# A change to a kernel

A Trainium2 kernel in raw Bass. Each change is traced through the code before it is run; then its result is given, and at the end why.

## The inputs

From the reference program:

~~~python
D_MODEL = 1024
BATCH = 1
SEQ = 512
DEPTH = 1
D_A = D_MODEL
K_A = 3
D_B = D_MODEL
K_B = 31
N_MEM = 256
N_HEADS = 4
HEAD_DIM = D_MODEL // N_HEADS
D_ATT = N_HEADS * HEAD_DIM
N_BRANCH = 3
D_FF = 2816
K_F = 3
EPS = 1e-6
IN_SPLITS = (3 * D_A, 3 * D_A + 2 * D_B, 3 * D_A + 2 * D_B + D_ATT)
D_IN = 3 * D_A + 2 * D_B + D_ATT + N_BRANCH * D_MODEL
N_MIXERS = 4
NEG = -1e30
BIG = 1e30
T5_BUCKETS = 32
T5_MAX_DIST = 128
ATTN_HEADS = 16
HEAD_DIM_2 = D_MODEL // ATTN_HEADS
KV_HEADS = 4
GQA = ATTN_HEADS // KV_HEADS
Q_BLOCK = 128
SWA_WINDOW = 128
RWKV_HEAD = 64
RWKV_HEADS = D_MODEL // RWKV_HEAD
RWKV_LORA_W = 64
RWKV_LORA_A = 64
RWKV_GN_EPS = 64e-5
NSA_CMP_LEN = 32
NSA_CMP_STRIDE = 16
NSA_CMP_HIDDEN = 128
NSA_SEL_LEN = 64
NSA_TOPK = 16
NSA_WINDOW = 512
NSA_SEL_QCHUNK = 64
LRU_WIDTH = 1280
LRU_BLOCKS = 16
LRU_BLOCK = LRU_WIDTH // LRU_BLOCKS
LRU_C = 8.0
CONV_WIDTH = 4
_drawn_inputs = setup_inputs
def setup_inputs(seed=0):
    out = dict(first_inputs(seed))
    for name, value in second_inputs(seed + 1).items():
        if name != "x":
            out[name + "_2"] = value
    return out
def setup_inputs(seed=0):
    import zlib
    import numpy as np
    out = dict(_drawn_inputs(seed))
    spreads = {}
    factors = {'norm_mix_g': 2.859,
     'norm_mem_g': 8.0,
     'b_gate': 8.0,
     'conv_b_bias': 4.177,
     'ln_b_g': 7.733,
     'ln_b_b': 8.0,
     'norm_ffn_g': 4.333,
     'norm_final_g': 2.913,
     'norm_g_2': 5.023,
     'a_sinks_2': 33.825}
    for name, (base, spread) in spreads.items():
        noise = np.random.default_rng([zlib.crc32(name.encode()), seed]).standard_normal(out[name].shape)
        drawn = base * np.exp(spread * noise) if base else spread * noise
        out[name] = __import__('jax').numpy.asarray(drawn.astype(out[name].dtype))
    for name, factor in factors.items():
        out[name] = (out[name] * factor).astype(out[name].dtype)
    return out
~~~

## The kernel

This version passes the check below. Parts that the changes do not touch are left out, as marked.

~~~python
from contextlib import ExitStack
import concourse.bass as bass
from concourse import mybir
F32 = mybir.dt.float32
F32R = mybir.dt.float32r
ALU = mybir.AluOpType
ACT = mybir.ActivationFunctionType
AX_X = mybir.AxisListType.X
P = 128
SEQ = 512
D = 1024
KT = D // P
MEM = 256
TAPS = 31
F_TILES = 22
HEADS_A, HEADS_B, KV_B = 4, 16, 4
WINDOW = 128
EPS = 1e-6
NEG = -1e30
UNIT = KT * P
SLOTS = 4
R_KV = 0
R_LONG = 4
R_Q = 8
R_SHORT = 10
R_MIX_A = 16
R_MIX_C = 20
R_MIX_B = 24
R_OUT = 28
R_UP = 30
R_DOWN = 41
R_QKV = 47
R_Z = 50
R_LAST = 52
ROUNDS = 54
DOWN_SKIPS = 4
X_TILES = (6, 7, 9, 10, 11, 13, 14, 15)
CONV_LONG = (5, 4)
CONV_Q = 5
CONV_SHORT = (6, 0, 2, 6, 0, 4)
CONV_A = 5
CONV_ENDS = 3
LN_MEAN = 4
LN_CENTRE = {5: (0, 1), 6: (2, 3), 7: (4, 5), 8: (6, 7)}
LN_TOTAL = 9
LN_ROOT = 10
LN_TILES = {11: (0, 1), 12: (2, 3), 13: (4, 5), 14: (6, 7)}
Z_BANK = 3
PARAMS = {}
# ... lines 50 to 55 left out
N_PARAMS = _at
N_MEM, N_X, N_LN, N_FFN, N_FINAL, N_LAST = range(6)
def build(nc, weights, x, mem, params, consts, table, onehot, out):
    with ExitStack() as ctx:
        base = 16512
        top = [0]
        def sb(name, shape, dt, kb=None):
            n = 4
            for v in shape[1:]:
                n *= v
            if kb is None:
                at = TEMPS + top[0]
                top[0] += (n + 31) // 32 * 32
            else:
                at = int(kb * 1024)
            return nc.alloc_sbuf_tensor_at(name, shape, dt, offset=base + at)
        TEMPS = 185 * 1024
        def sem(name):
            return ctx.enter_context(nc.semaphore(name))
# ... lines 75 to 97 left out
        f_high = sb("f_high", [P, F_TILES, SEQ], F32R, 97)
        f_low = sb("f_low", [P, F_TILES, SEQ], F32R, 141)
        x2 = sb("x2", [P, KT, SEQ], F32, 48)
        bias = sb("bias", [P, HEADS_B, 2 * P], F32, 64)
        y_res = sb("y_res", [P, KT, SEQ], F32, 80)
        xn_high = sb("xn_high", [P, KT, SEQ], F32R, 97)
        xn_low = sb("xn_low", [P, KT, SEQ], F32R, 113)
        q2 = sb("q2", [P, KT, SEQ], F32, 129)
        k2 = sb("k2", [P, 2, SEQ], F32, 145)
        v2 = sb("v2", [P, 4, 2 * P], F32, 149)
        z = sb("z", [P, KT, SEQ], F32, 153)
        o2 = sb("o2", [P, KT, SEQ], F32, 48)
        o2_high = sb("o2_high", [P, KT, SEQ], F32R, 129)
        o2_low = sb("o2_low", [P, KT, SEQ], F32R, 48)
        x3 = sb("x3", [P, KT, SEQ], F32, 97)
        result = sb("result", [P, KT, SEQ], F32, 153)
        probs = sb("probs", [P, 4, 2 * P], F32, 177)
        probs_t = sb("probs_t", [P, 2, SEQ], F32, 181)
# ... lines 116 to 121 left out
        convs = sb("convs", [P, 2, SEQ], F32)
        conv_acc, conv_sum = convs[:, 0, :], convs[:, 1, :]
        sw_probs_t.append(convs)
        part = sb("part", [P, 2, SEQ], F32)
        square = sb("square", [P, 2, SEQ], F32)
        sum_sq = sb("sum_sq", [P, SEQ], F32)
        stat_col = sb("stat_col", [P, 8], F32)
        root_col = sb("root_col", [P, 8], F32)
# ... lines 130 to 132 left out
        gain2 = sb("gain2", [P, KT], F32)
# ... lines 134 to 137 left out
        mean = conv_sum
        sum_gained = conv_sum
        ffn_y = [gate[:, 0, :], gate[:, 1, :], conv_acc, conv_sum]
        strip = sb("strip", [HEADS_B, 3 * P], F32, 64)
        table_sb = sb("table_sb", [32, HEADS_B], F32, 66)
        onehot_sb = sb("onehot_sb", [32, 3 * P], F32, 68)
        neg_sb = sb("neg_sb", [HEADS_B, 3 * P], F32, 70)
        ones, ident = ones_sb[:, :], ident_sb[:, :]
        def col(name, j):
            return par[:, bass.ds(j + PARAMS[name], 1)]
        acc = ctx.enter_context(nc.psum_tensor("acc", [P, SLOTS, SEQ], F32))
        side = ctx.enter_context(nc.psum_tensor("side", [P, 4, SEQ], F32))
        strip_dram = nc.dram_tensor("strip_dram", [HEADS_B, 3 * P], F32, kind="Internal")
        rows_dram = nc.dram_tensor("rows_dram", [P, HEADS_B * 3 * P], F32, kind="Internal")
# ... lines 152 to 154 left out
        unit_done = sem("unit_done")
        taken = [sem(f"result_taken{s}") for s in range(SLOTS)]
# ... lines 157 to 169 left out
        scaled = sem("scaled")
        act_high = sem("act_high")
        act_low = sem("act_low")
# ... lines 173 to 203 left out
        ffn_low = sem("ffn_low")
        tables_landed = sem("tables_landed")
        strip_done = sem("strip_done")
        strip_ready = sem("strip_ready")
        strip_stored = sem("strip_stored")
        bias_landed = sem("bias_landed")
        gain2_done = sem("gain2_done")
# ... lines 211 to 214 left out
        second_step = sem("second_step")
        root2_done = sem("root2_done")
        rstd2_ready = sem("rstd2_ready")
        y_ready = sem("y_ready")
        sw_scores = sem("sw_scores")
        sw_step = sem("sw_step")
        sw_minus = sem("sw_minus")
# ... lines 222 to 235 left out
        stored = sem("stored")
        def uses(m, s):
            if not isinstance(m, int) or m < R_QKV:
                return m
            if m < R_LAST:
                return m - DOWN_SKIPS
            return R_Z - DOWN_SKIPS + m - R_LAST + (KT if s == Z_BANK else 0)
        def at_least(eng, s, n):
            if not isinstance(n, int) or n > 0:
                eng.wait_ge(s, n)
        def older(step):
            return sum(1 for t in range(step) if t % 8 >= 2)
        GATE_EARLY = {10: 0, 11: 1, 12: 2, 13: 3}
        def take_window(act, it):
            p, n = it // 4, it % 4
            act.wait_ge(sw_pv, it + 1)
            act.activation(o2[:, 4 * p:4 * p + 4, n * P:(n + 1) * P],
                           acc[:, 2, :].rearrange("p (r c) -> p r c", r=4), ACT.Copy).then_inc(sw_out, 1)
        block = ctx.enter_context(nc.Block())
        @block.sync
# ... lines 256 to 271 left out
        def _(pool):
            pool.memset(long_u[:, :, 0:1], 0.0).then_inc(pads_set, 1)
            pool.memset(conv_sum, 0.0).then_inc(pads_set, 1)
            pool.wait_ge(ln_low, KT)
            pool.dma_start(x1[:, :, :], x).then_inc(x_again, 16)
            pool.wait_ge(unit_done, 4 * R_DOWN)
            pool.dma_start(table_sb[:, :], table).then_inc(tables_landed, 16)
            pool.dma_start(onehot_sb[:, :], onehot[0:32, :]).then_inc(tables_landed, 16)
            pool.dma_start(neg_sb[:, :], onehot[32:48, :]).then_inc(tables_landed, 16)
            pool.wait_ge(strip_ready, 1)
            pool.dma_start(strip_dram[:, :], strip[:, :]).then_inc(strip_stored, 16)
            pool.wait_ge(strip_stored, 16)
            row = HEADS_B * 3 * P
            pool.dma_start(rows_dram[:, :], bass.AP(strip_dram, 0, [[0, P], [1, row]])).then_inc(strip_stored, 16)
            pool.wait_ge(strip_stored, 32)
            toeplitz = bass.AP(rows_dram, P - 1, [[row - 1, P], [3 * P, HEADS_B], [1, 2 * P]])
            pool.dma_start(bias[:, :, :], toeplitz).then_inc(bias_landed, 16)
            pool.wait_ge(bias_landed, 16)
        @block.scalar
        def _(act):
            def round_high(m, s):
                if isinstance(m, int) and m >= ROUNDS:
                    return
                act.wait_ge(landed[s], 16 * m + 16)
                at_least(act, unit_done, 4 * m + (s - 3))
                act.activation(w_high[:, s, :], raw[s][:, :], ACT.Copy).then_inc(weight_high, 1)
            def ahead(m, s):
                round_high(m + (s + 2) // 4, (s + 2) % 4)
            def squares(norm, k, src, width, *waits):
                n = KT * norm + k
                for w in waits:
                    act.wait_ge(*w)
                at_least(act, square_added, n - 1)
                act.activation(square[:, k % 2, 0:width], src, ACT.Square).then_inc(squared, 1)
            def root(norm, n=SEQ // P):
                act.wait_ge(recip_done, norm + 1)
                act.activation(root_col[:, 0:n], stat_col[:, 0:n], ACT.Sqrt).then_inc(root_done, 1)
            def high_tiles(first, high, width):
                for k in range(KT):
                    act.wait_ge(scaled, first + k + 1)
                    act.activation(high[:, k, :], part[:, k % 2, 0:width], ACT.Copy).then_inc(act_high, 1)
            def gate_of(m, half, bias_col=None):
                act.wait_ge(unit_done, 4 * m + (2 * half + 1))
                at_least(act, taken[2 * half + 1], m)
                act.activation(gate[:, half, :], acc[:, 2 * half, :], ACT.Sigmoid,
                               bias=0.0 if bias_col is None else bias_col).then_inc(taken[2 * half], 1)
            def x_high(k):
                act.wait_ge(scaled, KT + k + 1)
                act.activation(h_high[:, k, :], part[:, k % 2, :], ACT.Copy).then_inc(act_high, 1)
            act.dma_start(ones, consts[:, 0:P]).then_inc(par_landed, 16)
            act.dma_start(ident, consts[:, P:2 * P]).then_inc(par_landed, 16)
# ... lines 323 to 395 left out
            def mix_round(m, first, branch, extra=None):
                for s in range(SLOTS):
                    ahead(m, s)
                    if s % 2 == 1:
                        gate_of(m, s // 2, col("gate_b", 2 * m + (s // 2 - 2 * first + KT * branch)))
                    if extra:
                        extra(m, s)
            def merge_high(m, s):
                if s % 2 == 1:
                    j = 2 * m + (s // 2 - 2 * R_MIX_B)
                    act.wait_ge(merge_done, j + (KT + 1))
                    act.activation(m_high[:, j, :], merged[:, j, :], ACT.Copy).then_inc(merged_high, 1)
# ... lines 408 to 426 left out
            def residual_round(m, first, norm, src):
                for s in range(SLOTS):
                    ahead(m, s)
                    n = 4 * m + (s - 4 * first)
                    act.wait_ge(taken[s], uses(first, s) + 1 + (m - first))
                    at_least(act, square_added, n + (KT * norm - 1))
                    act.activation(square[:, s % 2, :], src[:, n, :], ACT.Square).then_inc(squared, 1)
# ... lines 434 to 437 left out
            def up_round(m):
                for s in range(SLOTS):
# ... lines 440 to 442 left out
                    w = 3 * j + (3 * F_TILES * (s % 2) + 2)
                    act.wait_ge(unit_done, 4 * m + (s + 1))
                    at_least(act, ffn_mul, 2 * m + (half - 2 * R_UP - 1))
                    act.activation(ffn_y[s], acc[:, s, :], ACT.Copy, scale=col("ffn_w", w)).then_inc(ffn_first, 1)
                    if s % 2 == 1:
                        act.wait_ge(taken[s - 1], m + 1)
                        act.activation(ffn_y[s - 1], ffn_y[s - 1], ACT.Silu).then_inc(ffn_silu, 1)
                        act.wait_ge(ffn_mul, j + 1)
                        act.activation(f_high[:, j, :], part[:, half, :], ACT.Copy).then_inc(ffn_high, 1)
            up_round(R_UP)
            with act.Fori(R_UP + 1, R_DOWN) as m:
                up_round(m)
            def down_body(i):
                for e in range(12):
                    m, s, n = 3 * i + (R_DOWN + e // 4), e % 4, 4 * i + e // 3
                    ahead(m, s)
                    if e % 3 == 2:
                        act.wait_ge(taken[e // 3], i + (R_DOWN + 1))
                        at_least(act, square_added, n + (KT * N_FINAL - 1))
                        act.activation(square[:, e // 3 % 2, :], x2[:, n, :], ACT.Square).then_inc(squared, 1)
                        at_least(act, gained_added, n - 1)
                        act.activation(gate[:, e // 3 % 2, :], x2[:, n, :], ACT.Square, scale=col("g_final", n))\
                           .then_inc(gained_squared, 1)
            for i in range(2):
                down_body(i)
            act.wait_ge(second_step, 2)
            act.activation(root_col[:, 4:8], stat_col[:, 4:8], ACT.Sqrt, scale=float(D)).then_inc(root2_done, 1)
            root(N_FINAL)
            high_tiles(3 * KT, xn_high, SEQ)
            for m in range(R_QKV, R_QKV + 2):
                for s in range(SLOTS):
                    ahead(m, s)
                    act.wait_ge(unit_done, 4 * m + s + 1)
                    act.activation(q2[:, 4 * (m - R_QKV) + s, :], acc[:, s, :], ACT.Copy, scale=1.0 / 8)\
                       .then_inc(taken[s], 1)
            m = R_QKV + 2
            for s in range(SLOTS):
                ahead(m, s)
                if s == 2:
                    continue
                act.wait_ge(unit_done, 4 * m + s + 1)
                if s < 2:
                    act.activation(k2[:, s, :], acc[:, s, :], ACT.Copy).then_inc(taken[s], 1)
                else:
                    for t in range(2):
                        act.activation(v2[:, 2 * t:2 * t + 2, :],
                                       acc[:, 2 + t, :].rearrange("p (a c) -> p a c", a=2), ACT.Copy)\
                           .then_inc(taken[2 + t], 1)
            def exps(step):
                lo = 0 if step % 8 >= 2 else P
                pr, sm = sw_probs[step % 3], sw_small[step % 3]
                act.wait_ge(sw_minus, step + 1)
                act.wait_ge(sw_step, 6 * step + 6)
                for r in range(4):
                    act.activation(pr[:, r, lo:], pr[:, r, lo:], ACT.Exp, bias=sm[:, 0, r:r + 1],
                                   accum_out=sm[:, 1, r:r + 1]).then_inc(sw_exp, 1)
                act.activation(sm[:, 2, :], sm[:, 2, :], ACT.Exp).then_inc(sw_exp, 1)
            def silus(tiles):
                for k in tiles:
                    act.activation(z[:, k, :], z[:, k, :], ACT.Silu).then_inc(z_silu, 1)
            for step in range(3):
                exps(step)
            for step in range(2 * KT):
# ... lines 506 to 508 left out
                at_least(act, sw_pv, (step - 3) // 2 + 1)
                act.activation(sw_probs_t[step % 3][:, 1, :], acc[:, 1, :], ACT.Copy).then_inc(sw_turned_act, 1)
                if step % 2 == 0 and step:
                    take_window(act, step // 2 - 1)
                if step + 3 < 2 * KT:
                    exps(step + 3)
                if step % 2 == 1:
                    j = step // 2
                    act.wait_ge(unit_done, 4 * R_Z + j + 1)
                    act.activation(z[:, j, :], acc[:, Z_BANK, :], ACT.Copy).then_inc(taken[Z_BANK], 1)
                    act.wait_ge(taken[Z_BANK], uses(R_Z, 0) + j + 1)
                if step == min(GATE_EARLY) - 1:
                    silus(range(4))
                if step in GATE_EARLY:
                    k = GATE_EARLY[step]
                    act.wait_ge(gated, k + 1)
                    act.activation(o2_high[:, k, :], part[:, k % 2, :], ACT.Copy).then_inc(gated_high, 1)
            take_window(act, KT - 1)
            silus(range(4, KT))
            for k in range(4, KT):
                act.wait_ge(gated, k + 1)
                act.activation(o2_high[:, k, :], part[:, k % 2, :], ACT.Copy).then_inc(gated_high, 1)
            for m in range(R_LAST, ROUNDS):
                residual_round(m, R_LAST, N_LAST, x3)
            root(N_LAST)
        @block.tensor
        def _(pe):
            def product(m, s, moving, width=SEQ, blocks=range(KT), bank=None, first=True, last=True,
                        used=None, ready=None, skip=0, ends=True):
                bank = s if bank is None else bank
                pe.wait_ge(weight_low, 4 * m + (s + 1))
                if first:
                    at_least(pe, taken[bank], uses(m, bank) if used is None else used)
                for b, k in enumerate(blocks):
                    if ready:
                        pe.wait_ge(ready[0], ready[1] + k + 1)
                    for w, v in ((w_high, 0), (w_high, 1), (w_low, 0)):
                        mm = pe.matmul(acc[:, bank, 0:width], w[:, s, (skip + b) * P:(skip + b + 1) * P],
                                       moving[v][:, k, :], start=first and b == 0 and w is w_high and v == 0,
                                       stop=last and b == len(blocks) - 1 and w is w_low)
                if ends:
                    mm.then_inc(unit_done, 1)
            def two(m, s, moving, ready, width=SEQ):
                for i in range(2):
                    pe.wait_ge(weight_low, 4 * m + (s + i + 1))
                    at_least(pe, taken[s + i], uses(m, s + i))
                for k in range(KT):
                    pe.wait_ge(ready[0], ready[1] + k + 1)
                    for i in range(2):
                        for w, v in ((w_high, 0), (w_high, 1), (w_low, 0)):
                            mm = pe.matmul(acc[:, s + i, 0:width], w[:, s + i, k * P:(k + 1) * P],
                                           moving[v][:, k, :], start=k == 0 and w is w_high and v == 0,
                                           stop=k == KT - 1 and w is w_low)
                        if k == KT - 1:
                            mm.then_inc(unit_done, 1)
# ... lines 564 to 576 left out
            def total(norm, width):
                pe.wait_ge(square_added, KT * (norm + 1))
                for t in range(width // P):
                    mm = pe.matmul(side[:, 3, t:t + 1], sum_sq[:, t * P:(t + 1) * P], ones[:, 0:1],
                                   start=True, stop=True)
                mm.then_inc(stat_done, 1)
            def spread(norm, width):
                pe.wait_ge(root_done, norm + 1)
                for t in range(width // P):
                    mm = pe.matmul(side[:, 3, t * P:(t + 1) * P], root_col[:, t:t + 1].broadcast_to((P, P)), ident,
                                   start=True, stop=True)
                mm.then_inc(rstd_ready, 1)
# ... lines 589 to 644 left out
            def mix_round(m, moving):
                for s in range(SLOTS):
                    product(m, s, h if s % 2 == 0 else moving)
# ... lines 648 to 680 left out
            def down_body(i):
                for e in range(12):
                    m, s = 3 * i + (R_DOWN + e // 4), e % 4
                    blocks = (range(0, 8), range(8, 15), range(15, 22))[e % 3]
                    if e < 3:
                        pe.wait_ge(ffn_low, blocks[-1] + 1)
                    product(m, s, (f_high, f_low), blocks=blocks, bank=e // 3, first=e % 3 == 0,
                            last=e % 3 == 2, used=i + R_DOWN)
            down_body(0)
            pe.wait_ge(tables_landed, 48)
            pe.matmul(side[0:HEADS_B, 2, 0:3 * P], table_sb[:, :], onehot_sb[:, :], start=True, stop=True)\
              .then_inc(strip_done, 1)
            down_body(1)
            total(N_FINAL, SEQ)
            pe.wait_ge(gained_added, KT)
            for t in range(SEQ // P):
                mm = pe.matmul(side[:, 2, t:t + 1], sum_gained[:, t * P:(t + 1) * P], ones[:, 0:1],
                               start=True, stop=True)
            mm.then_inc(gained_stat, 1)
            pe.wait_ge(root2_done, 1)
            for t in range(SEQ // P):
                mm = pe.matmul(side[:, 2, t * P:(t + 1) * P], root_col[:, 4 + t:5 + t].broadcast_to((P, P)), ident,
                               start=True, stop=True)
            mm.then_inc(rstd2_ready, 1)
            xn = (xn_high, xn_low)
            two(R_QKV, 0, xn, (act_low, 3 * KT))
            spread(N_FINAL, SEQ)
            for s in range(2, SLOTS):
                product(R_QKV, s, xn)
            for s in range(SLOTS):
                product(R_QKV + 1, s, xn)
            for s in range(2):
                product(R_QKV + 2, s, xn)
            rows(R_QKV + 2, 2, xn, 4)
            def window_of(step):
                g, n = 2 * (step // 8) + step % 2, step % 8 // 2
                return g, g // 2, 64 * (g % 2), n, (0, 1) if n else (1,)
            def scores(step):
                g, p, at, n, blocks = window_of(step)
                at_least(pe, sw_step, 6 * (step - 2) + 4)
                for r in range(4):
                    mm = pe.matmul(side[:, 2 * (step % 2) + r // 2, MEM * (r % 2) + P * blocks[0]:MEM * (r % 2) + MEM],
                                   q2[at:at + 64, 4 * p + r, n * P:(n + 1) * P],
                                   k2[at:at + 64, p, (n - 1 + blocks[0]) * P:(n + 1) * P], start=True, stop=True)
                mm.then_inc(sw_scores, 1)
            def turn(step):
                blocks = window_of(step)[4]
                pe.wait_ge(sw_ready, step + 1)
                at_least(pe, sw_turned_act, step)
                at_least(pe, sw_turned_dve, older(step))
                for b in blocks:
                    for r in range(4):
                        mm = pe.transpose(acc[:, b, r * P:(r + 1) * P], sw_probs[step % 3][:, r, b * P:(b + 1) * P],
                                          ident)
                mm.then_inc(sw_turned, 1)
            def outputs(it):
                step = 2 * it
                n, blocks = window_of(step)[3:]
                pe.wait_ge(sw_turned_act, step + 2)
                at_least(pe, sw_turned_dve, older(step + 2))
                at_least(pe, sw_out, it)
                for b in blocks:
                    for e in range(2):
                        g, _, at = window_of(step + e)[:3]
                        mm = pe.matmul(acc[at:at + 64, 2, :], v2[:, n - 1 + b, g * 64:(g + 1) * 64],
                                       sw_probs_t[(step + e) % 3][:, b, :], start=b == blocks[0], stop=b == 1)
                mm.then_inc(sw_pv, 1)
            for s in range(SLOTS):
                pe.wait_ge(taken[s], uses(R_Z, s))
            for step in range(3):
                scores(step)
            for step in range(2 * KT):
                turn(step)
# ... lines 754 to 770 left out
        def _(dve):
            def take_low(m, s):
                if isinstance(m, int) and m >= ROUNDS:
                    return
                dve.wait_ge(weight_high, 4 * m + (s + 1))
                dve.tensor_tensor(w_low[:, s, :], raw[s][:, :], w_high[:, s, :].bitcast(F32), ALU.subtract)\
                   .then_inc(weight_low, 1)
            def ahead(m, s):
                take_low(m + (s + 2) // 4, (s + 2) % 4)
            def clear_sum(n):
                dve.memset(sum_sq[:, :], 0.0).then_inc(sum_cleared, 1)
            def add_square(norm, k, slot, width=SEQ):
                n = k + KT * norm
                dve.wait_ge(squared, n + 1)
                at_least(dve, square_added, n)
                dve.wait_ge(sum_cleared, norm + 1)
                dve.tensor_tensor(sum_sq[:, 0:width], sum_sq[:, 0:width], square[:, slot, 0:width], ALU.add)\
                   .then_inc(square_added, 1)
            def mean_square(norm, width):
                n = width // P
                dve.wait_ge(stat_done, norm + 1)
                dve.tensor_scalar(stat_col[:, 0:n], side[:, 3, 0:n], 1.0 / D, EPS, ALU.mult, ALU.add)\
                   .then_inc(stat_read, 1)
                dve.wait_ge(stat_read, norm + 1)
                dve.reciprocal(stat_col[:, 0:n], stat_col[:, 0:n]).then_inc(recip_done, 1)
                clear_sum(norm + 1)
            def scale_tile(first, k, src, gain, width):
                dve.scalar_tensor_tensor(part[:, k % 2, 0:width], src, col(gain, k), side[:, 3, 0:width],
                                         ALU.mult, ALU.mult).then_inc(scaled, 1)
            def low_tile(first, k, high, low, width):
                dve.wait_ge(act_high, first + k + 1)
                dve.tensor_tensor(low[:, k, :], part[:, k % 2, 0:width], high[:, k, :].bitcast(F32), ALU.subtract)\
                   .then_inc(act_low, 1)
            def scale_all(norm, first, src, gain, high, low, width):
                dve.wait_ge(rstd_ready, norm + 1)
                for k in range(KT):
                    at_least(dve, act_low, first + k - 1)
                    scale_tile(first, k, src[:, k, :], gain, width)
                    if k:
                        low_tile(first, k - 1, high, low, width)
                low_tile(first, KT - 1, high, low, width)
# ... lines 812 to 857 left out
            def conv_by(n, at=[0]):
                for _ in range(n):
                    conv(at[0] // steps, [at[0] % steps])
                    at[0] += 1
# ... lines 862 to 956 left out
            def conv_part(m, s):
                conv_by(CONV_A)
# ... lines 959 to 989 left out
            def merge_low(m, s):
                if s % 2 == 1:
                    j = 2 * m + (s // 2 - 2 * R_MIX_B)
                    dve.wait_ge(merged_high, j + 1)
                    dve.tensor_tensor(m_low[:, j, :], merged[:, j, :], m_high[:, j, :].bitcast(F32), ALU.subtract)\
                       .then_inc(merged_low, 1)
# ... lines 996 to 998 left out
            def residual_round(m, first, norm, dst, src):
                for s in range(SLOTS):
                    ahead(m, s)
                    n = 4 * m + (s - 4 * first)
                    dve.wait_ge(unit_done, 4 * m + (s + 1))
                    dve.tensor_tensor(dst[:, n, :], acc[:, s, :], src[:, n, :], ALU.add).then_inc(taken[s], 1)
                    add_square(norm, n, s % 2)
# ... lines 1006 to 1009 left out
            def up_round(m):
                for s in range(SLOTS):
# ... lines 1012 to 1017 left out
                    dve.scalar_tensor_tensor(y[:, 1:SEQ], acc[:, s, 0:SEQ - 1], col("ffn_w", w + 1), y[:, 1:SEQ],
                                             ALU.mult, ALU.add).then_inc(ffn_step, 1)
                    dve.wait_ge(ffn_step, 4 * m + (s + 1 - 4 * R_UP))
                    dve.scalar_tensor_tensor(y[:, 2:SEQ], acc[:, s, 0:SEQ - 2], col("ffn_w", w), y[:, 2:SEQ],
                                             ALU.mult, ALU.add).then_inc(taken[s], 1)
                    if s % 2 == 1:
                        dve.wait_ge(taken[s], m + 1)
                        dve.wait_ge(ffn_silu, j + 1)
                        at_least(dve, ffn_low, j - 1)
                        dve.tensor_tensor(part[:, half, :], ffn_y[s - 1], y, ALU.mult).then_inc(ffn_mul, 1)
                        dve.wait_ge(ffn_high, j + 1)
                        dve.tensor_tensor(f_low[:, j, :], part[:, half, :], f_high[:, j, :].bitcast(F32),
                                          ALU.subtract).then_inc(ffn_low, 1)
            up_round(R_UP)
            with dve.Fori(R_UP + 1, R_DOWN) as m:
                up_round(m)
            def down_body(i):
                for e in range(12):
                    m, s, n = 3 * i + (R_DOWN + e // 4), e % 4, 4 * i + e // 3
                    ahead(m, s)
                    if e % 3 == 2:
                        dve.wait_ge(unit_done, 4 * m + (s + 1))
                        dve.tensor_tensor(x2[:, n, :], acc[:, e // 3, :], x1[:, n, :], ALU.add)\
                           .then_inc(taken[e // 3], 1)
                        add_square(N_FINAL, n, e // 3 % 2)
                        dve.wait_ge(gained_squared, n + 1)
                        at_least(dve, gained_added, n)
                        dve.tensor_tensor(sum_gained, sum_gained, gate[:, e // 3 % 2, :], ALU.add)\
                           .then_inc(gained_added, 1)
            dve.wait_ge(ffn_mul, F_TILES)
            dve.memset(sum_gained, 0.0).then_inc(gained_cleared, 1)
            dve.wait_ge(gained_cleared, 1)
            g_final = par[:, PARAMS["g_final"]:PARAMS["g_final"] + KT]
            g_second = par[:, PARAMS["g_second"]:PARAMS["g_second"] + KT]
            dve.tensor_tensor(gain2[:, :], g_final, g_second, ALU.mult).then_inc(gain2_done, 1)
            down_body(0)
            dve.wait_ge(strip_done, 1)
            dve.tensor_tensor(strip[:, :], side[0:HEADS_B, 2, 0:3 * P], neg_sb[:, :], ALU.add).then_inc(strip_ready, 1)
            down_body(1)
            dve.wait_ge(stat_done, N_FINAL + 1)
            dve.tensor_scalar(stat_col[:, 0:4], side[:, 3, 0:4], 1.0 / D, EPS, ALU.mult, ALU.add)\
               .then_inc(stat_read, 1)
            dve.wait_ge(stat_read, N_FINAL + 1)
            dve.wait_ge(gained_stat, 1)
            dve.scalar_tensor_tensor(stat_col[:, 4:8], stat_col[:, 0:4], EPS * D, side[:, 2, 0:4],
                                     ALU.mult, ALU.add).then_inc(second_step, 1)
            dve.wait_ge(second_step, 1)
            dve.reciprocal(stat_col[:, 4:8], stat_col[:, 4:8]).then_inc(second_step, 1)
            dve.reciprocal(stat_col[:, 0:4], stat_col[:, 0:4]).then_inc(recip_done, 1)
            clear_sum(N_FINAL + 1)
            dve.wait_ge(gain2_done, 1)
            dve.wait_ge(rstd2_ready, 1)
            for k in range(KT):
                at_least(dve, act_low, 3 * KT + k - 1)
                dve.scalar_tensor_tensor(part[:, k % 2, :], x2[:, k, :], gain2[:, k:k + 1], side[:, 2, :],
                                         ALU.mult, ALU.mult).then_inc(scaled, 1)
                if k:
                    low_tile(3 * KT, k - 1, xn_high, xn_low, SEQ)
            low_tile(3 * KT, KT - 1, xn_high, xn_low, SEQ)
            for m in range(R_QKV, R_Z):
                for s in range(SLOTS):
                    ahead(m, s)
                    k = 4 * (m - R_QKV) + s
                    if k == 0:
                        continue
                    if k == 1:
                        dve.wait_ge(rstd_ready, N_FINAL + 1)
                    if k <= KT:
                        k -= 1
                        dve.scalar_tensor_tensor(y_res[:, k, :], x2[:, k, :], col("g_final", k), side[:, 3, :],
                                                 ALU.mult, ALU.mult).then_inc(y_ready, 1)
            dve.wait_ge(bias_landed, 16)
            def biased(step):
                g, n = 2 * (step // 8) + step % 2, step % 8 // 2
                lo = 0 if n else P
                pr, sm = sw_probs[step % 3], sw_small[step % 3]
                dve.wait_ge(sw_scores, step + 1)
                at_least(dve, sw_turned, step - 2)
                for r in range(4):
                    at = MEM * (r % 2)
                    dve.tensor_tensor_reduce(pr[:, r, lo:], side[:, 2 * (step % 2) + r // 2, at + lo:at + MEM],
                                             bias[:, 4 * g + r, lo:], 1.0, NEG, ALU.add, ALU.max,
                                             sm[:, 3, r:r + 1]).then_inc(sw_step, 1)
                dve.wait_ge(sw_step, 6 * step + 4)
                sink = par[:, PARAMS["sinks"] + 4 * g:PARAMS["sinks"] + 4 * g + 4]
                dve.tensor_tensor(sm[:, 5, :], sm[:, 3, :], sink, ALU.max).then_inc(sw_step, 1)
                dve.wait_ge(sw_step, 6 * step + 5)
                dve.tensor_scalar(sm[:, 0, :], sm[:, 5, :], -1.0, None, ALU.mult).then_inc(sw_minus, 1)
                dve.tensor_tensor(sm[:, 2, :], sink, sm[:, 5, :], ALU.subtract).then_inc(sw_step, 1)
            def normalised(step):
                lo = 0 if step % 8 >= 2 else P
                pr, sm = sw_probs[step % 3], sw_small[step % 3]
                dve.wait_ge(sw_exp, 5 * step + 5)
                dve.tensor_tensor(sm[:, 4, :], sm[:, 1, :], sm[:, 2, :], ALU.add).then_inc(sw_sum, 1)
                dve.wait_ge(sw_sum, step + 1)
                dve.reciprocal(sm[:, 4, :], sm[:, 4, :]).then_inc(sw_recip, 1)
                dve.wait_ge(sw_recip, step + 1)
                dve.tensor_tensor(pr[:, :, lo:], pr[:, :, lo:],
                                  sm[:, 4, :].unsqueeze(2).broadcast_to((P, 4, 2 * P - lo)), ALU.mult)\
                   .then_inc(sw_ready, 1)
            def gate_tile(k):
                dve.wait_ge(z_silu, k + 1)
                dve.wait_ge(sw_out, 4 * (k // 4) + 4)
                at_least(dve, gated_low, k - 1)
                dve.tensor_tensor(part[:, k % 2, :], o2[:, k, :], z[:, k, :], ALU.mult).then_inc(gated, 1)
            def gated_low_of(k):
                dve.wait_ge(gated_high, k + 1)
                dve.tensor_tensor(o2_low[:, k, :], part[:, k % 2, :], o2_high[:, k, :].bitcast(F32), ALU.subtract)\
                   .then_inc(gated_low, 1)
            biased(0)
            biased(1)
            normalised(0)
            biased(2)
            for step in range(2 * KT):
                if step % 2 == 0:
                    ahead(R_Z + step // 8, step // 2 % 4)
                if step % 8 >= 2:
                    dve.wait_ge(sw_turned, step + 1)
                    at_least(dve, sw_pv, (step - 3) // 2 + 1)
                    dve.tensor_copy(sw_probs_t[step % 3][:, 0, :], acc[:, 0, :]).then_inc(sw_turned_dve, 1)
                if step + 1 < 2 * KT:
                    normalised(step + 1)
# ... lines 1140 to 1142 left out
                    gate_tile(GATE_EARLY[step])
                if step + 3 < 2 * KT:
                    biased(step + 3)
            for k in range(4, KT):
                gate_tile(k)
                if k > 4:
                    gated_low_of(k - 1)
# ... lines 1150 to 1154 left out
            for k in range(KT):
                dve.scalar_tensor_tensor(result[:, k, :], x3[:, k, :], col("g_last", k), side[:, 3, :],
                                         ALU.mult, ALU.mult).then_inc(result_ready, 1)
def distance_columns():
    import numpy as np
# ... lines 1160 to 1170 left out
def kernel(**inputs):
# ... lines 1172 to 1175 left out
    def units(w):
        n = w.shape[1] // P
        return w.reshape(KT, P, n, P).transpose(2, 1, 0, 3).reshape(n, P, UNIT)
    def pairs(u, v):
        return np.stack([u, v], 1).reshape(-1, P, UNIT)
# ... lines 1181 to 1201 left out
    def channels(t):
        return np.ascontiguousarray(t.reshape(-1, KT, P).transpose(2, 1, 0))
    def cols(t):
        t = np.atleast_2d(t)
        return t.reshape(t.shape[0], -1, P).transpose(2, 1, 0).reshape(P, -1)
# ... lines 1207 to 1222 left out
    args = [nc.dram_tensor(n, v.shape, mybir.dt.from_np(v.dtype), kind="ExternalInput").ap()
            for n, v in arrays.items()]
    out = nc.dram_tensor("out", (P, KT, SEQ), F32, kind="ExternalOutput").ap()
# ... lines 1226 to 1230 left out
~~~

## The check

Each version is built for the chip and then run in the instruction-level simulator with its race detector on. The run must end, and the outputs must be finite and agree with the reference within bounds. A version can fail by a data race, a semaphore race, a deadlock, NaN or inf, wrong values, a read of memory that it has not written, or a refusal by the build. The simulator fills memory that was never written with NaN and refuses most reads of bytes that still belong to an earlier tile.

## Change 1, to the kernel above

~~~diff
--- before.py
+++ after.py
@@ -98,10 +98,10 @@
         f_high = sb("f_high", [P, F_TILES, SEQ], F32R, 97)
         f_low = sb("f_low", [P, F_TILES, SEQ], F32R, 141)
         x2 = sb("x2", [P, KT, SEQ], F32, 48)
-        bias = sb("bias", [P, HEADS_B, 2 * P], F32, 64)
-        y_res = sb("y_res", [P, KT, SEQ], F32, 80)
-        xn_high = sb("xn_high", [P, KT, SEQ], F32R, 97)
-        xn_low = sb("xn_low", [P, KT, SEQ], F32R, 113)
+        bias = sb("bias", [P, HEADS_B, 2 * P], F32, 113)
+        y_res = sb("y_res", [P, KT, SEQ], F32, 97)
+        xn_high = sb("xn_high", [P, KT, SEQ], F32R, 80)
+        xn_low = sb("xn_low", [P, KT, SEQ], F32R, 64)
         q2 = sb("q2", [P, KT, SEQ], F32, 129)
         k2 = sb("k2", [P, 2, SEQ], F32, 145)
         v2 = sb("v2", [P, 4, 2 * P], F32, 149)
@@ -109,7 +109,7 @@
         o2 = sb("o2", [P, KT, SEQ], F32, 48)
         o2_high = sb("o2_high", [P, KT, SEQ], F32R, 129)
         o2_low = sb("o2_low", [P, KT, SEQ], F32R, 48)
-        x3 = sb("x3", [P, KT, SEQ], F32, 97)
+        x3 = sb("x3", [P, KT, SEQ], F32, 80)
         result = sb("result", [P, KT, SEQ], F32, 153)
         probs = sb("probs", [P, 4, 2 * P], F32, 177)
         probs_t = sb("probs_t", [P, 2, SEQ], F32, 181)
@@ -138,10 +138,11 @@
         mean = conv_sum
         sum_gained = conv_sum
         ffn_y = [gate[:, 0, :], gate[:, 1, :], conv_acc, conv_sum]
-        strip = sb("strip", [HEADS_B, 3 * P], F32, 64)
-        table_sb = sb("table_sb", [32, HEADS_B], F32, 66)
-        onehot_sb = sb("onehot_sb", [32, 3 * P], F32, 68)
-        neg_sb = sb("neg_sb", [HEADS_B, 3 * P], F32, 70)
+        strip = part[0:HEADS_B, 0, 0:3 * P]
+        neg_sb = part[0:HEADS_B, 1, 0:3 * P]
+        onehot_sb = convs[0:32, 0, 0:3 * P]
+        table_sb = convs[0:32, 0, 3 * P:3 * P + HEADS_B]
+        rstd2 = square[:, 0, :]
         ones, ident = ones_sb[:, :], ident_sb[:, :]
         def col(name, j):
             return par[:, bass.ds(j + PARAMS[name], 1)]
@@ -215,6 +216,7 @@
         second_step = sem("second_step")
         root2_done = sem("root2_done")
         rstd2_ready = sem("rstd2_ready")
+        rstd2_kept = sem("rstd2_kept")
         y_ready = sem("y_ready")
         sw_scores = sem("sw_scores")
         sw_step = sem("sw_step")
@@ -274,17 +276,18 @@
             pool.memset(conv_sum, 0.0).then_inc(pads_set, 1)
             pool.wait_ge(ln_low, KT)
             pool.dma_start(x1[:, :, :], x).then_inc(x_again, 16)
-            pool.wait_ge(unit_done, 4 * R_DOWN)
-            pool.dma_start(table_sb[:, :], table).then_inc(tables_landed, 16)
-            pool.dma_start(onehot_sb[:, :], onehot[0:32, :]).then_inc(tables_landed, 16)
-            pool.dma_start(neg_sb[:, :], onehot[32:48, :]).then_inc(tables_landed, 16)
+            pool.wait_ge(ffn_low, F_TILES)
+            pool.dma_start(table_sb, table).then_inc(tables_landed, 16)
+            pool.dma_start(onehot_sb, onehot[0:32, :]).then_inc(tables_landed, 16)
+            pool.dma_start(neg_sb, onehot[32:48, :]).then_inc(tables_landed, 16)
             pool.wait_ge(strip_ready, 1)
-            pool.dma_start(strip_dram[:, :], strip[:, :]).then_inc(strip_stored, 16)
+            pool.dma_start(strip_dram[:, :], strip).then_inc(strip_stored, 16)
             pool.wait_ge(strip_stored, 16)
             row = HEADS_B * 3 * P
             pool.dma_start(rows_dram[:, :], bass.AP(strip_dram, 0, [[0, P], [1, row]])).then_inc(strip_stored, 16)
             pool.wait_ge(strip_stored, 32)
             toeplitz = bass.AP(rows_dram, P - 1, [[row - 1, P], [3 * P, HEADS_B], [1, 2 * P]])
+            pool.wait_ge(unit_done, 4 * R_QKV)
             pool.dma_start(bias[:, :, :], toeplitz).then_inc(bias_landed, 16)
             pool.wait_ge(bias_landed, 16)
         @block.scalar
@@ -463,31 +466,26 @@
                         at_least(act, gained_added, n - 1)
                         act.activation(gate[:, e // 3 % 2, :], x2[:, n, :], ACT.Square, scale=col("g_final", n))\
                            .then_inc(gained_squared, 1)
+                        act.activation(xn_high[:, n, :], x2[:, n, :], ACT.Copy, scale=gain2[:, n:n + 1])\
+                           .then_inc(act_high, 1)
+            act.wait_ge(gain2_done, 1)
             for i in range(2):
                 down_body(i)
-            act.wait_ge(second_step, 2)
-            act.activation(root_col[:, 4:8], stat_col[:, 4:8], ACT.Sqrt, scale=float(D)).then_inc(root2_done, 1)
-            root(N_FINAL)
-            high_tiles(3 * KT, xn_high, SEQ)
-            for m in range(R_QKV, R_QKV + 2):
-                for s in range(SLOTS):
-                    ahead(m, s)
-                    act.wait_ge(unit_done, 4 * m + s + 1)
-                    act.activation(q2[:, 4 * (m - R_QKV) + s, :], acc[:, s, :], ACT.Copy, scale=1.0 / 8)\
-                       .then_inc(taken[s], 1)
-            m = R_QKV + 2
-            for s in range(SLOTS):
-                ahead(m, s)
-                if s == 2:
-                    continue
-                act.wait_ge(unit_done, 4 * m + s + 1)
-                if s < 2:
-                    act.activation(k2[:, s, :], acc[:, s, :], ACT.Copy).then_inc(taken[s], 1)
-                else:
-                    for t in range(2):
-                        act.activation(v2[:, 2 * t:2 * t + 2, :],
-                                       acc[:, 2 + t, :].rearrange("p (a c) -> p a c", a=2), ACT.Copy)\
-                           .then_inc(taken[2 + t], 1)
+            for m in range(R_QKV, R_Z):
+                for s in range(SLOTS):
+                    ahead(m, s)
+                    if m == R_QKV and s == 1:
+                        act.wait_ge(second_step, 2)
+                        act.activation(root_col[:, 4:8], stat_col[:, 4:8], ACT.Sqrt, scale=float(D))\
+                           .then_inc(root2_done, 1)
+                        root(N_FINAL)
+            act.wait_ge(root2_done, 1)
+            act.wait_ge(unit_done, 4 * R_Z)
+            for t in range(4):
+                v = act.activation(v2[:, t, :], acc[:, 2 + t // 2, 2 * P * (t % 2):2 * P * (t % 2 + 1)], ACT.Copy,
+                                   scale=root_col[:, 4 + t:5 + t])
+                if t % 2 == 1:
+                    v.then_inc(taken[2 + t // 2], 1)
             def exps(step):
                 lo = 0 if step % 8 >= 2 else P
                 pr, sm = sw_probs[step % 3], sw_small[step % 3]
@@ -499,6 +497,7 @@
                 act.activation(sm[:, 2, :], sm[:, 2, :], ACT.Exp).then_inc(sw_exp, 1)
             def silus(tiles):
                 for k in tiles:
+                    act.wait_ge(taken[Z_BANK], uses(R_Z, 0) + k + 1)
                     act.activation(z[:, k, :], z[:, k, :], ACT.Silu).then_inc(z_silu, 1)
             for step in range(3):
                 exps(step)
@@ -512,11 +511,6 @@
                     take_window(act, step // 2 - 1)
                 if step + 3 < 2 * KT:
                     exps(step + 3)
-                if step % 2 == 1:
-                    j = step // 2
-                    act.wait_ge(unit_done, 4 * R_Z + j + 1)
-                    act.activation(z[:, j, :], acc[:, Z_BANK, :], ACT.Copy).then_inc(taken[Z_BANK], 1)
-                    act.wait_ge(taken[Z_BANK], uses(R_Z, 0) + j + 1)
                 if step == min(GATE_EARLY) - 1:
                     silus(range(4))
                 if step in GATE_EARLY:
@@ -688,25 +682,25 @@
                             last=e % 3 == 2, used=i + R_DOWN)
             down_body(0)
             pe.wait_ge(tables_landed, 48)
-            pe.matmul(side[0:HEADS_B, 2, 0:3 * P], table_sb[:, :], onehot_sb[:, :], start=True, stop=True)\
+            pe.matmul(side[0:HEADS_B, 2, 0:3 * P], table_sb, onehot_sb, start=True, stop=True)\
               .then_inc(strip_done, 1)
             down_body(1)
+            xn = (xn_high, xn_low)
+            two(R_QKV, 0, xn, (act_low, 3 * KT))
             total(N_FINAL, SEQ)
             pe.wait_ge(gained_added, KT)
             for t in range(SEQ // P):
                 mm = pe.matmul(side[:, 2, t:t + 1], sum_gained[:, t * P:(t + 1) * P], ones[:, 0:1],
                                start=True, stop=True)
             mm.then_inc(gained_stat, 1)
+            product(R_QKV, 2, xn)
             pe.wait_ge(root2_done, 1)
             for t in range(SEQ // P):
                 mm = pe.matmul(side[:, 2, t * P:(t + 1) * P], root_col[:, 4 + t:5 + t].broadcast_to((P, P)), ident,
                                start=True, stop=True)
             mm.then_inc(rstd2_ready, 1)
-            xn = (xn_high, xn_low)
-            two(R_QKV, 0, xn, (act_low, 3 * KT))
             spread(N_FINAL, SEQ)
-            for s in range(2, SLOTS):
-                product(R_QKV, s, xn)
+            product(R_QKV, 3, xn)
             for s in range(SLOTS):
                 product(R_QKV + 1, s, xn)
             for s in range(2):
@@ -1044,6 +1038,10 @@
                         at_least(dve, gained_added, n)
                         dve.tensor_tensor(sum_gained, sum_gained, gate[:, e // 3 % 2, :], ALU.add)\
                            .then_inc(gained_added, 1)
+                        dve.wait_ge(act_high, 3 * KT + n + 1)
+                        dve.scalar_tensor_tensor(xn_low[:, n, :], x2[:, n, :], gain2[:, n:n + 1],
+                                                 xn_high[:, n, :].bitcast(F32), ALU.mult, ALU.subtract)\
+                           .then_inc(act_low, 1)
             dve.wait_ge(ffn_mul, F_TILES)
             dve.memset(sum_gained, 0.0).then_inc(gained_cleared, 1)
             dve.wait_ge(gained_cleared, 1)
@@ -1052,8 +1050,15 @@
             dve.tensor_tensor(gain2[:, :], g_final, g_second, ALU.mult).then_inc(gain2_done, 1)
             down_body(0)
             dve.wait_ge(strip_done, 1)
-            dve.tensor_tensor(strip[:, :], side[0:HEADS_B, 2, 0:3 * P], neg_sb[:, :], ALU.add).then_inc(strip_ready, 1)
+            dve.tensor_tensor(strip, side[0:HEADS_B, 2, 0:3 * P], neg_sb, ALU.add).then_inc(strip_ready, 1)
             down_body(1)
+            def root_times(k):
+                dve.wait_ge(unit_done, 4 * R_QKV + k + 1)
+                dst, scale = (q2[:, k, :], 1.0 / 8) if k < KT else (k2[:, k - KT, :], 1.0)
+                dve.scalar_tensor_tensor(dst, acc[:, k % 4, :], scale, rstd2, ALU.mult, ALU.mult)\
+                   .then_inc(taken[k % 4], 1)
+            for s in range(2):
+                ahead(R_QKV, s)
             dve.wait_ge(stat_done, N_FINAL + 1)
             dve.tensor_scalar(stat_col[:, 0:4], side[:, 3, 0:4], 1.0 / D, EPS, ALU.mult, ALU.add)\
                .then_inc(stat_read, 1)
@@ -1065,27 +1070,22 @@
             dve.reciprocal(stat_col[:, 4:8], stat_col[:, 4:8]).then_inc(second_step, 1)
             dve.reciprocal(stat_col[:, 0:4], stat_col[:, 0:4]).then_inc(recip_done, 1)
             clear_sum(N_FINAL + 1)
-            dve.wait_ge(gain2_done, 1)
-            dve.wait_ge(rstd2_ready, 1)
-            for k in range(KT):
-                at_least(dve, act_low, 3 * KT + k - 1)
-                dve.scalar_tensor_tensor(part[:, k % 2, :], x2[:, k, :], gain2[:, k:k + 1], side[:, 2, :],
-                                         ALU.mult, ALU.mult).then_inc(scaled, 1)
-                if k:
-                    low_tile(3 * KT, k - 1, xn_high, xn_low, SEQ)
-            low_tile(3 * KT, KT - 1, xn_high, xn_low, SEQ)
             for m in range(R_QKV, R_Z):
                 for s in range(SLOTS):
-                    ahead(m, s)
                     k = 4 * (m - R_QKV) + s
-                    if k == 0:
-                        continue
-                    if k == 1:
+                    if k > 1:
+                        ahead(m, s)
+                    if k == 2:
+                        dve.wait_ge(rstd2_ready, 1)
+                        dve.tensor_copy(rstd2, side[:, 2, :]).then_inc(rstd2_kept, 1)
+                        dve.wait_ge(rstd2_kept, 1)
+                        for j in range(2):
+                            root_times(j)
                         dve.wait_ge(rstd_ready, N_FINAL + 1)
-                    if k <= KT:
-                        k -= 1
-                        dve.scalar_tensor_tensor(y_res[:, k, :], x2[:, k, :], col("g_final", k), side[:, 3, :],
-                                                 ALU.mult, ALU.mult).then_inc(y_ready, 1)
+                    if 2 <= k < KT + 2:
+                        root_times(k)
+                        dve.scalar_tensor_tensor(y_res[:, k - 2, :], x2[:, k - 2, :], col("g_final", k - 2),
+                                                 side[:, 3, :], ALU.mult, ALU.mult).then_inc(y_ready, 1)
             dve.wait_ge(bias_landed, 16)
             def biased(step):
                 g, n = 2 * (step // 8) + step % 2, step % 8 // 2
@@ -1124,6 +1124,9 @@
                 dve.wait_ge(gated_high, k + 1)
                 dve.tensor_tensor(o2_low[:, k, :], part[:, k % 2, :], o2_high[:, k, :].bitcast(F32), ALU.subtract)\
                    .then_inc(gated_low, 1)
+            def gate_result(j):
+                dve.wait_ge(unit_done, 4 * R_Z + j + 1)
+                dve.tensor_tensor(z[:, j, :], acc[:, Z_BANK, :], rstd2, ALU.mult).then_inc(taken[Z_BANK], 1)
             biased(0)
             biased(1)
             normalised(0)
@@ -1131,6 +1134,8 @@
             for step in range(2 * KT):
                 if step % 2 == 0:
                     ahead(R_Z + step // 8, step // 2 % 4)
+                    if step:
+                        gate_result(step // 2 - 1)
                 if step % 8 >= 2:
                     dve.wait_ge(sw_turned, step + 1)
                     at_least(dve, sw_pv, (step - 3) // 2 + 1)
@@ -1143,6 +1148,7 @@
                     gate_tile(GATE_EARLY[step])
                 if step + 3 < 2 * KT:
                     biased(step + 3)
+            gate_result(KT - 1)
             for k in range(4, KT):
                 gate_tile(k)
                 if k > 4:
~~~

### Trace

1. The diff in order.
 - bias, y_res, xn_high, xn_low and x3 move to 113, 97, 80, 64 and 80 KiB.
 - strip, neg, onehot and table become views of part and convs; rstd2 is square[:, 0, :].
 - A semaphore rstd2_kept is added.
 - Pool's table loads wait for ffn_low 22, and the bias load waits for unit_done 188.
 - ACT: xn_high is made inside down_body, the q2 and k2 copies leave, v2 is scaled by root_col, the z copies leave, and silus waits on taken[3].
 - PE: two(R_QKV) runs before the statistics, product 2 before the second spread.
 - DVE: xn_low in down_body, root_times on acc banks 0 to 3, y_res shifted to k-2, and gate_result for z.

2. Addresses. f_high spans 97 to 141 and f_low 141 to 185. xn_low (64 to 80) and xn_high (80 to 96) lie outside both, so both may be written during the down rounds. Does bias at 113 hit f_high? `pool.wait_ge(unit_done, 4 * R_QKV)` is 188, which is every down product. y_res at 97 is written after rstd_ready, later on PE than those products. x1's address is left out. If it shares 80 KiB with xn_high, tile n is overwritten only after ACT waits taken[e // 3], when x1[n] has been read. This closes.

3. Table views. part and conv_acc are last used in the up rounds. ffn_low 22 follows the last f_low subtract, which follows ffn_mul 22, so both are free. onehot takes columns 0 to 383 of convs row 0 and table takes 384 to 399; sum_gained is row 1. PE waits tables_landed 48, and DVE reads neg after strip_done. gate_tile rewrites part after `dve.wait_ge(bias_landed, 16)`, which follows the strip store. Closed.

4. Down body. gain2 is written before DVE's down_body and ACT waits gain2_done. For n=0, 3 and 7 DVE waits act_high 25, 28 and 32; ACT's base is 24, the old 3*KT. DVE's read of x2[n] follows `squared`, which ACT issued after seeing taken, so its own write has completed. Scalar and tensor operands are SBUF, fp32, and start at partition 0.

5. Weights and possible deadlock. The last down ahead gives take_low(47,1), so weight_low is 190, which `two` needs. DVE then makes (47,2) and (47,3). ACT makes their high parts at unit_done 187 and 188, before waiting second_step 2. PE product 2 needs weight_low 191, already coming. DVE at k=2 takes (48,0), needing weight_high 193; ACT supplies it after root(N_FINAL) and unit_done 189. product(48,0) needs taken[0] 44, given by root_times(0). product(49,1) needs weight_low 198, from k=7, and taken[1] 45, from root_times(5). No cycle.

6. rstd2. DVE copies side bank 2, waits rstd2_kept, and uses it. Earlier squares in slot 0 were all read by DVE's adds. ACT next writes square in R_LAST, after `silus` has waited taken[3] for k up to 7, which covers gate_result(7). Whether left-out lines give square to an attention list is not settled here.

7. v2. ACT's four writes use root_col[:, 4 + t], one column per 128-token block. root2_done is awaited, and taken[2] and taken[3] get one increment each, reaching 46. The value is right, because projection commutes with a per-token scale; q2 and k2 are multiplied by the spread form in the same way.

8. Is side bank 3 still protected? In the new loop k=9 runs `ahead(m, s)`, which is take_low(49,3) and makes weight_low 200. Next comes root_times(9), raising taken[1] to 46. Only then does y_res[:, 7, :] read `side[:, 3, :]`, incrementing y_ready.
 PE, after rows, waits taken[s] for uses(R_Z, s) = 46 on each bank, then runs scores(0), scores(1), scores(2). scores(1) writes side bank 2*(1 % 2) + r // 2: banks 2 and 3. Its own wait is `at_least(pe, sw_step, 6 * (step - 2) + 4)`, with -2, so none.

9. Which PE wait could cover the y_res[7] read? taken[0] 46 is root_times(8) and taken[1] 46 is root_times(9), both issued before that read. taken[2] and taken[3] 46 come from ACT, which waited unit_done 200 and root2_done; neither follows y_res[7]. ACT's last rounding, (50,1), waits unit_done 198 and its raw load. The weight_low increments after the read are (50,0) and (50,1), at k=10 and 11; nothing printed on PE before scores(1) waits for 201. rows is partly left out, but its weights end at 200.

10. Before the change, y_res[7] was issued at k=8, ahead of take_low(49,3) at k=9. The wait for the round-49 weights therefore put PE behind that read. The shift to k-2 puts the read behind this last increment, and the k2 products' taken increments precede it as well. The order is lost for exactly one tile: y_res[6] at k=8 precedes root_times(9). Bank 2 is safe, since its copy precedes every root_times.

11. In time, rows is long and y_res[7] follows root_times(9) at once, so numbers probably stay right. Issue order on two engines is still no ordering. The Trainium skill's PSUM page says TensorE writes and VectorE reads of one bank and quadrant must be guarded by semaphore.

12. Remaining: gate_result(j) at step 2j+2 waits unit_done 200+j+1. silus(0..3) at ACT step 9 needs gate_result(3), issued at DVE step 8. gate_result(7) precedes gate_tile(4). x3 at 80 replaces xn_high after the z products. No second fault is visible.

13. Forecast: the unordered pair is DVE's y_res[7] read of side bank 3 and PE's scores(1) write to the same bank. It exists on every schedule for a detector that follows semaphores. The residual doubt is an ordering wait in the left-out part of rows, or a detector that looks only at real overlap.

Verdict before the run: it fails with a data race (chance of passing: 27 in 100).

### Result

The version failed with a data race.

~~~text
PsumBankConflict: PSUM bank conflict (core 0): PE WRITE(side) and the earlier DVE READ(side) both use PSUM bank 7, partitions 0-31, and nothing orders them: the earlier instruction is DVE instruction #937 and engine PE is only synchronized with DVE instructions through #936.
Prior Instruction I-7818 : DVE TensorScalarPtr out=[dt.float32@y_res_79_set+3584:[[4096, 128], [1, 512]]] in=[dt.float32@x2_77_set+3584:[[4096, 128], [1, 512]], dt.float32@par_95_set+483:[[516, 128], [1, 1]], dt.float32@side_set+1536:[[2048, 128], [1, 512]]] op0=AluOpType.mult reverse0=False op1=AluOpType.mult reverse1=False apply_transpose=False is_tensor_scalar_addr=False is_scalar_tensor_tensor=True is_tensor_tensor_scan=False negate_second_output=False  update:S[y_ready]++1
Current Instruction I-5253 :  PE Matmult out=[dt.float32@side_set+1664:[[2048, 128], [1, 128]]] in=[dt.float32@k2_83_set+65536:[[1024, 64], [1, 128]], dt.float32@q2_82_set+263168:[[4096, 64], [1, 128]]] start_tensor_calc=True stop_tensor_calc=True tile_size=(64, 128) tile_position=(64, 0) 
~~~

## Trying a fix

Steps 8 to 10 found it: DVE #937 is the read of `side[:, 3, :]` into `y_res[:, 7, :]`, PSUM bank 7, and root_times(9) is #936, the last DVE instruction PE is synchronized with before scores(1) writes there.

~~~diff
--- before.py
+++ after.py
@@ -742,4 +742,5 @@
             for s in range(SLOTS):
                 pe.wait_ge(taken[s], uses(R_Z, s))
+            pe.wait_ge(y_ready, KT)
             for step in range(3):
                 scores(step)
~~~

All eight printed y_ready increments come from the y_res reads, so a count of KT puts every read of side bank 3 before the first scores. No deadlock follows: y_res[7] needs unit_done 198, which PE gives before rows, and weights already on their way. The new layout and the rstd2 slot have not yet been checked beyond scores(1); a hidden use of square in left-out lines is the main remaining risk. Chance of passing: 85 in 100.

The patched version passed the check.

The run bears out the cause and shows no further fault under the checker; the patched version was not run on a chip. The patch cures the fault: PE now waits for all eight `y_ready` increments. It also holds back `scores(0)`, which writes only side banks 0 and 1 and does not need the wait. The try's worry about `square` was a guess at left-out lines.

## Why change 1 failed

The deciding rule comes from the PSUM page of the Trainium skill: a TensorE write and a VectorE read of one bank and quadrant need a semaphore between them. Before the change, the weight_low count of 200 that `rows` likely awaits (its body is left out) supplied that order. The change issues the read for `y_res[:, 7, :]` behind that increment and behind `root_times(9)`, so no increment that PE awaits before `scores(1)` follows the read. On a chip a real overlap raises a collision error; intervening work makes it look unlikely, but nothing forbids it.

The trace in hindsight. The forecast was right, by the reported cause. Steps 8 and 9 decided it, and both hold.

Steps 9 and 10 lean on `rows`, of which only the call is printed. The failing run settles the doubt of step 13: no ordering wait there covers this read. Step 11's guess that the numbers stay right was not tested, since the run stopped at the conflict. Step 2's x1 address and step 6's doubt about `square` rested on left-out lines; the patched version's pass shows no fault there under the checker.

To carry over. When a change moves a read of a PSUM bank, find which semaphore increment used to order the bank's next writer on another engine behind that read. Check that an increment the writer waits for, directly or through another engine, still comes from the read itself, or from a later compute instruction or a drain of the reading engine, for the last tile in particular.
